# A change to a kernel

A Trainium2 kernel in Tile. Each change is traced through the code before it is run; then its result is given, and at the end why.

## The inputs

From the reference program:

~~~python
D_MODEL = 1024
BATCH = 1
SEQ = 2048
DEPTH = 1
D_MIX = D_MODEL
HEAD_DIM = 64
A_WIDTH = D_MIX // 4
A_BLOCKS = A_WIDTH // HEAD_DIM
A_BLOCK = HEAD_DIM
CONV_W = 4
LRU_C = 8.0
B_WIDTH = 3 * D_MIX // 8
B_HEADS = B_WIDTH // HEAD_DIM
B_DK = HEAD_DIM
B_DV = HEAD_DIM
B_FDIM = B_HEADS * B_DK
CHUNK = 64
C_WIDTH = D_MIX - A_WIDTH - B_WIDTH
C_HEADS = C_WIDTH // HEAD_DIM
C_HEAD = HEAD_DIM
C_LORA_W = 64
C_LORA_A = 64
C_LORA_G = 128
C_COLS = 3 * C_WIDTH + C_LORA_W + C_LORA_A + C_LORA_G
P_SIZES = (A_WIDTH, A_WIDTH, B_FDIM, B_FDIM, B_WIDTH, B_WIDTH, C_COLS)
P_WIDTH = 2 * A_WIDTH + 2 * B_FDIM + 2 * B_WIDTH + C_COLS
D_FF = -(-8 * D_MODEL // (3 * 256)) * 256
NORM_EPS = 1e-6
GN_EPS = 64e-5
kernel_name = 'hybrid_rglru_hgrn2_rwkv7_block'
_first_inputs = setup_inputs
_narrow_inputs = setup_inputs
~~~

The reference program's inputs, by name, type and shape:

~~~text
x: float32 [1, 2048, 1024]
c: float32 [1, 1024]
norm1_g: float32 [1, 1024]
norm2_g: float32 [1, 1024]
ada_w: float32 [1, 1024, 6144]
ada_b: float32 [1, 6144]
w_in: float32 [1, 1024, 3456]
conv_w: float32 [1, 4, 256]
conv_b: float32 [1, 256]
rg_w: float32 [1, 4, 64, 64]
rg_b: float32 [1, 256]
ig_w: float32 [1, 4, 64, 64]
ig_b: float32 [1, 256]
lru_lam: float32 [1, 256]
hgrn_lb: float32 [1, 384]
rwkv_mu: float32 [1, 1408]
rwkv_w0: float32 [1, 384]
rwkv_w_up: float32 [1, 64, 384]
rwkv_a0: float32 [1, 384]
rwkv_a_up: float32 [1, 64, 384]
rwkv_g_up: float32 [1, 128, 384]
rwkv_k_k: float32 [1, 384]
rwkv_k_a: float32 [1, 384]
rwkv_r_k: float32 [1, 6, 64]
rwkv_lnx_w: float32 [1, 384]
rwkv_lnx_b: float32 [1, 384]
mix_beta: float32 [1, 1024]
w_out: float32 [1, 1024, 1024]
ffn_w_gate: float32 [1, 1024, 2816]
ffn_w_up: float32 [1, 1024, 2816]
ffn_w_down: float32 [1, 2816, 1024]
final_g: float32 [1024]
~~~

## The kernel

This version passes the check below.

~~~python
from contextlib import contextmanager
import numpy as np
import concourse.bass as bass
import concourse.tile as tile
from concourse import mybir
from concourse._compat import with_exitstack
F = mybir.dt.float32
R = mybir.dt.float32r
I8 = mybir.dt.int8
AF = mybir.ActivationFunctionType
OP = mybir.AluOpType
PSUM = bass.MemoryType.PSUM
T = 2048
D = 1024
FF = 2816
TB = 512
KC = D // 128
NB = T // TB
NF = FF // 128
NIN = 27
NCH = TB // 64
NG = TB // 128
EPS = 1e-6
GN_EPS = 64e-5
DEC = 0.6065306597126334
PCOLS = {}
IN_ORDER = (25, 26, 19, 16, 22, 7, 4, 10, 13, 0, 2, 20, 17, 23, 8, 5, 11, 14, 1, 3, 21, 18, 24, 9, 6, 12, 15)
def _param_cols():
    n = 0
    for name, k in (("c", 8), ("n1", 8), ("n2", 8), ("ada_b", 48), ("conv_w", 8), ("conv_b", 2), ("rg_b", 2),
                    ("ig_b", 2), ("lam", 2), ("lb", 3), ("mu", 11), ("w0", 3), ("a0", 3), ("k_k", 3), ("k_a", 3),
                    ("r_k", 3), ("lnx_w", 3), ("lnx_b", 3), ("beta", 8), ("final_g", 8)):
        PCOLS[name] = (n, n + k)
        n += k
    return n
NPAR = _param_cols()
@with_exitstack
def hybrid_kernel(ctx, tc, x, par, ada_w, w_in, rgw, igw, w_up, a_up, g_up, w_out,
                  w_gate, w_upf, w_down, cst, msk, out):
    nc = tc.nc
    V, A, G, PE, SP = nc.vector, nc.scalar, nc.gpsimd, nc.tensor, nc.sync
    cp = ctx.enter_context(tc.tile_pool(name="cp", bufs=1))
    dp = ctx.enter_context(tc.tile_pool(name="dp", bufs=1))
    mp = ctx.enter_context(tc.tile_pool(name="mp", bufs=1))
    pp = ctx.enter_context(tc.tile_pool(name="pp", bufs=1, space=PSUM))
    clock = {"feed": 0, "mix": 1000000, "dense": 2000000}
    @contextmanager
    def level(name):
        outer = tc.cur_priority
        tc.cur_priority = clock[name]
        yield
        clock[name] = tc.cur_priority
        tc.cur_priority = outer
    def act(o, i, f=AF.Copy, **k):
        return A.activation(o, i, f, **k)
    def stt(o, a, s, b, op0, op1):
        return V.scalar_tensor_tensor(o, a, s, b, op0=op0, op1=op1)
    def ts(o, a, s1, s2, op0, op1):
        return V.tensor_scalar(o, a, s1, s2, op0=op0, op1=op1)
    NBUF = {"tr": 10, "th": 8}
    def tile_of(tag, dt=F):
        return mp.tile([128, 520], dt, name=tag, bufs=NBUF[tag])
    def tr_():
        return tile_of("tr")[:, 0:TB]
    def tr65_():
        return tile_of("tr").rearrange("p (c t) -> p c t", t=65)
    def th_():
        return tile_of("th")[:, 0:TB]
    def bank(tag, bufs):
        return pp.tile([128, 512], F, name=tag, bufs=bufs)
    def pm_():
        return bank("pm", 2)
    def ph_():
        return bank("ph", 2)
    def xs_():
        return dp.tile([128, TB], F, name="xs", bufs=11)
    def parts_():
        return dp.tile([128, TB], R, name="hh", bufs=16), dp.tile([128, TB], R, name="hl", bufs=16)
    P = cp.tile([128, NPAR], F, name="P")
    SP.dma_start(P, par)
    def pc(name, i=0):
        a, b = PCOLS[name]
        assert a + i < b
        return P[:, a + i:a + i + 1]
    def pcs(name):
        a, b = PCOLS[name]
        return P[:, a:b]
    C = mp.tile([128, 384 + 520], F, name="C")
    SP.dma_start(C, cst[:, 128:])
    ident = C[:, 0:128]
    cen = C[:, 128:256]
    gmask = C[:, 256:384]
    d0 = C[:, 384:904]
    M = mp.tile([128, 6, 64], I8, name="M")
    def raw_w(src):
        w = dp.tile([128, TB], F, name="wr", bufs=3)
        SP.dma_start(w[:, :src.shape[1]], src)
        return w
    V.tensor_copy(M.rearrange("p l t -> p (l t)"), raw_w(msk)[:, 0:384])
    cs = cp.tile([128, 8], F, name="cs")
    act(cs, pcs("c"), AF.Sigmoid)
    V.tensor_mul(cs, cs, pcs("c"))
    ab = PCOLS["ada_b"][0]
    Q = cp.tile([128, 80], F, name="Q")
    A1, B1 = Q[:, 64:72], Q[:, 72:80]
    aones = cp.tile([128, 128], R, name="aones")
    V.memset(aones.bitcast(F), 1.0)
    bones = cp.tile([128, 128], R, name="bones")
    V.tensor_copy(bones, raw_w(cst[:, 0:128])[:, 0:128])
    ones = cp.tile([128, 128], F, name="ones")
    V.memset(ones, 1.0)
    epsc = cp.tile([128, 3], F, name="epsc")
    V.memset(epsc[:, 0:1], EPS)
    V.memset(epsc[:, 1:2], GN_EPS)
    V.memset(epsc[:, 2:3], 1e-12)
    eps_n, eps_g, eps_k = epsc[:, 0:1], epsc[:, 1:2], epsc[:, 2:3]
    Q2 = cp.tile([128, 32], F, name="Q2")
    omu, nkk, oka, lb, olb = Q[:, 0:11], Q[:, 11:14], Q[:, 14:17], Q[:, 17:20], Q[:, 20:23]
    sp, nsp8, sp8 = Q[:, 24:26], Q[:, 26:28], Q[:, 28:30]
    s1, s2, s3 = Q[:, 32:35], Q[:, 35:38], Q[:, 38:41]
    A2, B2, G1, G2 = Q2[:, 0:8], Q2[:, 8:16], Q2[:, 16:24], Q2[:, 24:32]
    ts(omu, pcs("mu"), -1.0, 1.0, OP.mult, OP.add)
    ts(nkk, pcs("k_k"), -1.0, None, OP.mult, OP.bypass)
    ts(oka, pcs("k_a"), -1.0, 1.0, OP.mult, OP.add)
    V.tensor_sub(s1, pcs("lb"), pcs("lb"))
    act(s1, s1, AF.Exp)
    V.reciprocal(s2, s1)
    V.tensor_mul(s1, s1, s2)
    V.tensor_sub(lb, s1, s1)
    ts(olb, lb, -1.0, 1.0, OP.mult, OP.add)
    act(s1[:, 0:2], pcs("lam"), AF.Abs)
    act(s1[:, 0:2], s1[:, 0:2], AF.Exp, scale=-1.0)
    ts(s2[:, 0:2], s1[:, 0:2], 1.0, None, OP.add, OP.bypass)
    act(s3[:, 0:2], s2[:, 0:2], AF.Ln)
    ts(s2[:, 0:2], s2[:, 0:2], -1.0, None, OP.add, OP.bypass)
    ts(sp, s2[:, 0:2], 0.0, None, OP.is_equal, OP.bypass)
    V.tensor_add(s2[:, 0:2], s2[:, 0:2], sp)
    V.tensor_add(s3[:, 0:2], s3[:, 0:2], sp)
    V.reciprocal(s2[:, 0:2], s2[:, 0:2])
    V.tensor_mul(s3[:, 0:2], s3[:, 0:2], s2[:, 0:2])
    V.tensor_mul(s3[:, 0:2], s3[:, 0:2], s1[:, 0:2])
    ts(s2[:, 0:2], pcs("lam"), -1.0, 0.0, OP.mult, OP.max)
    V.tensor_add(sp, s2[:, 0:2], s3[:, 0:2])
    ts(nsp8, sp, -8.0, None, OP.mult, OP.bypass)
    ts(sp8, sp, 8.0, None, OP.mult, OP.bypass)
    wau = mp.tile([128, 384], F, name="wau")
    SP.dma_start(wau[0:64], w_up)
    SP.dma_start(wau[64:128], a_up)
    gup = mp.tile([128, 384], F, name="gup")
    SP.dma_start(gup, g_up)
    rgt = mp.tile([128, 2, 128], F, name="rgt")
    igt = mp.tile([128, 2, 128], F, name="igt")
    for j in range(2):
        SP.dma_start(rgt[:, j, :], rgw[j])
        SP.dma_start(igt[:, j, :], igw[j])
    ADA = {0: B1, 1: A1, 2: G1, 3: B2, 4: A2, 5: G2}
    def ada_tile(w, part, half, k):
        c = part * D + half * 512
        SP.dma_start(w, ada_w[k * 128:(k + 1) * 128, c:c + 512])
    def ada_products(p, w, k, start):
        for j in range(4):
            PE.matmul(p[:, j:j + 1], w[:, j * 128:(j + 1) * 128], cs[:, k:k + 1], start=(start and j == 0), stop=False,
                      skip_group_check=True)
    def ada_scale(part):
        if part in (1, 4):
            dst = ADA[part]
            stt(dst, dst, 1.0, pcs("n1" if part == 1 else "n2"), OP.add, OP.mult)
    def ada_first(part):
        p = ph_()
        for half in range(2):
            for k in range(KC):
                w = tile_of(("tr", "th")[k % 2])[:, 0:TB]
                ada_tile(w, part, half, k)
                ada_products(p[:, half * 4:half * 4 + 4], w, k, half == 0 and k == 0)
        o = ab + part * 8
        V.tensor_add(ADA[part], p[:, 0:8], P[:, o:o + 8])
        ada_scale(part)
    def ada_rest():
        for part in range(2, 6):
            dst, o = ADA[part], ab + part * 8
            for half in range(2):
                h = slice(half * 4, half * 4 + 4)
                with level("feed"):
                    acc = xs_()
                for k in range(KC):
                    with level("feed"):
                        w = dp.tile([128, TB], F, name="wr", bufs=3)
                        ada_tile(w, part, half, k)
                        if k:
                            stt(acc, w, cs[:, k:k + 1], acc, OP.mult, OP.add)
                        else:
                            ts(acc, w, cs[:, k:k + 1], None, OP.mult, OP.bypass)
                    yield
                with level("feed"):
                    p = bank("pd", 2)
                    for j in range(4):
                        PE.matmul(p[:, j:j + 1], acc[:, j * 128:(j + 1) * 128], ones[:, 0:1], start=(j == 0), stop=False,
                                  skip_group_check=True)
                    V.tensor_add(dst[:, h], p[:, 0:4], P[:, o:o + 8][:, h])
            with level("feed"):
                ada_scale(part)
    def split(src, hi, lo):
        act(hi, src)
        G.tensor_sub(lo, src, hi.bitcast(F))
    def split_v(src, hi, lo):
        act(hi, src)
        V.tensor_sub(lo, src, hi.bitcast(F))
    def load_w(src, fn):
        ws = []
        with level("feed"):
            for c in range(0, src.shape[1], TB):
                n = min(TB, src.shape[1] - c)
                w = raw_w(src[:, c:c + n])
                hi = dp.tile([128, TB], R, name="wh", bufs=4)
                lo = dp.tile([128, TB], R, name="wl", bufs=4)
                fn(w[:, :n], hi[:, :n], lo[:, :n])
                ws.append((hi, lo))
        return ws
    def project(h, ws):
        p = bank("pd", 2)
        n, tot = 0, 3 * len(h)
        with level("dense"):
            for k, (hh, hl) in enumerate(h):
                wh, wl = ws[k // 4]
                c = slice((k % 4) * 128, (k % 4 + 1) * 128)
                for a, b in ((wh, hh), (wh, hl), (wl, hh)):
                    PE.matmul(p, a[:, c], b, start=(n == 0), stop=(n == tot - 1))
                    n += 1
        return p
    def blocksum(src, p, tag):
        hi = tile_of(tag, R)[:, 0:TB]
        lo = tile_of(tag, R)[:, 0:TB]
        split_v(src, hi, lo)
        PE.matmul(p, bones, hi, start=True, stop=False)
        PE.matmul(p, bones, lo, start=False, stop=True)
        return p
    def rsqrt_of(r, p, scale, eps):
        act(r, p, AF.Ln, scale=scale, bias=eps)
        act(r, r, AF.Exp, scale=-0.5)
        return r
    def square_sum(s, t):
        q = xs_()
        act(q, t, AF.Square)
        if s is None:
            return q
        V.tensor_add(s, s, q)
        return s
    def rstd_of(s):
        hi, lo = parts_()
        split_v(s, hi, lo)
        p = bank("pd", 2)
        PE.matmul(p, aones, hi, start=True, stop=False)
        PE.matmul(p, aones, lo, start=False, stop=True)
        r = dp.tile([128, TB], F, name="rstd", bufs=2)
        return rsqrt_of(r, p, 1.0 / D, eps_n)
    def load_x(src, b, k):
        t = xs_()
        SP.dma_start(t, src[k, :, b * TB:(b + 1) * TB])
        return t
    def make_h(xt, rs, gain, shift, keep):
        hs = []
        for k in range(KC):
            t = xs_() if keep else xt[k]
            V.tensor_mul(t, xt[k], rs)
            act(t, t, AF.Identity, scale=gain[:, k:k + 1], bias=shift[:, k:k + 1])
            h = parts_()
            split(t, *h)
            hs.append(h)
        return hs
    pcar = cp.tile([128, 11], F, name="pcar")
    V.memset(pcar, 0.0)
    Hc = cp.tile([128, 3, 64], F, name="Hc")
    V.memset(Hc, 0.0)
    pd = tc.dram_tile([NIN, 128, T], F, name="pd")
    yd = tc.dram_tile([KC, 128, T], F, name="yd")
    def load_p(t, c, b):
        SP.dma_start(t, pd[c, :, b * TB:(b + 1) * TB])
        return t
    def shifted(b, i, t):
        p = tile_of("tr")
        V.tensor_copy(p[:, 7:8], pcar[:, i:i + 1])
        load_p(p[:, 8:520], 16 + i, b)
        V.tensor_copy(pcar[:, i:i + 1], p[:, 519:520])
        act(t, p[:, 8:520], AF.Copy, scale=omu[:, i:i + 1])
        stt(t, p[:, 7:519], pc("mu", i), t, OP.mult, OP.add)
        return t
    def lora(b):
        t1 = mp.tile([128, TB], F, name="l1", bufs=1)
        shifted(b, 9, t1)
        act(t1[0:64], t1[0:64], AF.Tanh)
        t2 = mp.tile([128, TB], F, name="l2", bufs=1)
        shifted(b, 10, t2)
        act(t2, t2, AF.Sigmoid)
        return t1, t2
    HD = ((slice(0, 64), slice(64, 128)), (slice(64, 128), slice(0, 64)))
    def after(i, j):
        tc.add_manual_dep(i.ins, j.ins.name,
                          mybir.DependencyInfo(mybir.DependencyClass.NoSync, mybir.DependencyReason.DATA),
                          reason="a whole-array product between two row tiles")
    def c64(t):
        return t.rearrange("p (c t) -> p c t", t=64)
    def rwkv(b, pr, lr):
        cols = slice(pr * 128, (pr + 1) * 128)
        l1, l2 = lr
        k = shifted(b, 3 + pr, tr_())
        pz = pm_()
        PE.matmul(pz, wau[0:64, cols], l1[0:64], start=True, stop=True)
        sc = tr65_()
        V.memset(sc[:, :, 0:1], 0.0)
        act(sc[:, :, 1:65], c64(pz), AF.Sigmoid, bias=pc("w0", pr))
        pz = pm_()
        PE.matmul(pz, wau[64:128, cols], l1[64:128], start=True, stop=True)
        a = tr_()
        act(a, pz, AF.Sigmoid, bias=pc("a0", pr))
        cum = tr65_()
        V.tensor_tensor_scan(cum.rearrange("p c t -> p (c t)"), d0, sc.rearrange("p c t -> p (c t)"), 0.0,
                             op0=OP.mult, op1=OP.add)
        E = tr65_()
        act(E, cum, AF.Exp, scale=-DEC)
        Ei = tr_()
        act(c64(Ei), cum[:, :, 1:65], AF.Exp, scale=DEC)
        sq = tr_()
        act(sq, k, AF.Square, scale=pc("k_k", pr))
        rn = rsqrt_of(sq, blocksum(sq, pm_(), "tr"), 1.0, eps_k)
        kap = tr_()
        stt(kap, k, nkk[:, pr:pr + 1], rn, OP.mult, OP.mult)
        KG = mp.tile([128, 2, NCH, 128], F, name="KG", bufs=1)
        BK = mp.tile([128, NCH, 128], F, name="BK", bufs=1)
        GB = mp.tile([128, NCH, 128], F, name="GB", bufs=1)
        VS = mp.tile([128, 2, NCH, 64], F, name="VS", bufs=1)
        for e in range(2):
            s, o = HD[e]
            V.tensor_mul(KG[s, e, :, 0:64], c64(kap)[s], E[s, :, 0:64])
        stt(kap, kap, -1.0, a, OP.mult, OP.mult)
        for e in range(2):
            s, o = HD[e]
            V.tensor_mul(BK[s, :, e * 64:e * 64 + 64], c64(kap)[s], c64(Ei)[s])
        ts(a, a, pc("k_a", pr), oka[:, pr:pr + 1], OP.mult, OP.add)
        V.tensor_mul(k, k, a)
        for e in range(2):
            s, o = HD[e]
            V.tensor_mul(BK[s, :, 64 - e * 64:128 - e * 64], c64(k)[s], c64(Ei)[s])
        r = shifted(b, pr, tr_())
        for e in range(2):
            s, o = HD[e]
            V.tensor_mul(KG[s, e, :, 64:128], c64(r)[s], E[s, :, 1:65])
        we = mp.tile([128, NCH], F, name="we", bufs=2)
        V.tensor_copy(we, E[:, :, 64])
        stt(r, r, pc("r_k", pr), k, OP.mult, OP.mult)
        v = shifted(b, 6 + pr, tr_())
        pb = blocksum(r, pm_(), "tr")
        p = pm_()
        for g in range(NG):
            PE.matmul(p[:, g * 128:(g + 1) * 128], v[:, g * 128:(g + 1) * 128], cen, start=True, stop=True)
        p4 = p.rearrange("p (g v) -> p g v", v=128)
        for e in range(2):
            s, o = HD[e]
            for par in range(2):
                src = p4[par * 64:par * 64 + 64, :, e * 64:e * 64 + 64]
                if e:
                    V.tensor_copy(VS[o, e, par:NCH:2, :], src)
                else:
                    act(VS[o, e, par:NCH:2, :], src)
        bonus = v
        V.tensor_mul(bonus, v, pb)
        for q in range(0, NCH, 4):
            for e in range(2):
                s, o = HD[e]
                p = pm_()
                for c in range(q, q + 4):
                    PE.matmul(p[:, (c - q) * 128:(c - q + 1) * 128], BK[s, c, :], KG[s, e, c, :], start=True, stop=True)
                pv = p.rearrange("p (c t) -> p c t", t=128)
                V.tensor_mul(GB[s, q:q + 4, :], pv[s], gmask[s, None, :].to_broadcast([64, 4, 128]))
                V.tensor_mul(KG[o, e, q:q + 4, :], pv[o], gmask[o, None, :].to_broadcast([64, 4, 128]))
        for q in range(0, NCH, 4):
            p = pm_()
            for c in range(q, q + 4):
                PE.transpose(p[:, (c - q) * 128:(c - q + 1) * 128], BK[:, c, :], ident)
            act(BK[:, q:q + 4, :], p.rearrange("p (c t) -> p c t", t=128))
        nd = tc.dram_tile([128, NCH, 64], F, name=f"nd{b}_{pr}")
        SP.dma_start(nd, GB[:, :, 0:64])
        NL = mp.tile([32, 32, 32], F, name="NL", bufs=1)
        for blk in range(4):
            b2 = blk % 2
            SP.dma_start(NL[blk * NCH:(blk + 1) * NCH],
                         nd[32 * blk:32 * blk + 32, :, 32 * b2:32 * b2 + 32].rearrange("j c i -> c j i"))
        V.memset(NL.rearrange("p a b -> p (a b)")[:, 0:1024:33], 1.0)
        for j in range(1, 31):
            n = 31 - j
            tmp = mp.tile([32, 240], F, name="ftmp", bufs=1)
            tv = tmp[:, :n * j].rearrange("p (c i) -> p c i", i=n)
            V.tensor_mul(tv, NL[:, 0:j, j:j + 1].to_broadcast([32, j, n]),
                         NL[:, j:j + 1, j + 1:32].to_broadcast([32, j, n]))
            V.tensor_add(NL[:, 0:j, j + 1:32], NL[:, 0:j, j + 1:32], tv)
        xd = tc.dram_tile([32, 32, 32], F, name=f"xd{b}_{pr}")
        SP.dma_start(xd, NL)
        for blk in range(4):
            b2 = blk % 2
            SP.dma_start(GB[32 * blk:32 * blk + 32, :, 32 * b2:32 * b2 + 32],
                         xd[blk * NCH:(blk + 1) * NCH].rearrange("l c i -> c l i"))
        XT = tr_().rearrange("p (two c t) -> p two c t", two=2, t=32)
        X1, TTt = XT[:, 0], XT[:, 1]
        for e in range(2):
            lo, up = slice(64 * e, 64 * e + 32), slice(64 * e + 32, 64 * e + 64)
            for c in range(NCH):
                V.transpose(X1[lo, c, :], GB[lo, c, 0:32])
            p = pm_()
            pv = p.rearrange("p (c t) -> p c t", t=64)
            for c in range(NCH):
                PE.matmul(pv[up, c, 0:32], GB[lo, c, 32:64], X1[lo, c, :], start=True, stop=True)
            V.tensor_copy(TTt[up], pv[up, :, 0:32])
            p = pm_()
            pv = p.rearrange("p (c t) -> p c t", t=64)
            for c in range(NCH):
                PE.matmul(pv[lo, c, 0:32], TTt[up, c, :], GB[up, c, 32:64], start=True, stop=True)
            V.tensor_copy(GB[lo, :, 32:64], pv[lo, :, 0:32])
        for e in range(2):
            s, o = HD[e]
            V.tensor_copy(VS[s, e, 0, :], Hc[s, pr, :])
        py = bank("py", 1)
        for c in range(NCH):
            pcn = pp.tile([128, 3, 64], F, name="pc", bufs=1)
            for e in range(2):
                s, o = HD[e]
                PE.matmul(pcn[s, 0, :], KG[:, e, c, 0:64], VS[:, e, c, :], start=True, stop=True)
            hw = mp.tile([128, 64], F, name="hw", bufs=2)
            w = we[:, c:c + 1]
            for e in range(2):
                s, o = HD[e]
                act(hw[s], VS[s, e, c, :], AF.Copy, scale=w[s])
            rs = mp.tile([128, 64], F, name="rs", bufs=2)
            V.tensor_copy(rs, pcn[:, 0, :])
            prev = None
            for e in range(2):
                s, o = HD[e]
                i1 = PE.matmul(pcn[s, 1, :], GB[s, c, 0:64], rs[s], start=True, stop=True)
                if prev is not None:
                    after(i1, prev)
                prev = PE.matmul(py[s, c * 64:c * 64 + 64], VS[:, e, c, :], KG[:, e, c, 64:128], start=(c == 0),
                                 stop=False, skip_group_check=True)
                after(prev, i1)
            V.tensor_copy(VS[0:64, 0, c, :], pcn[0:64, 1, :])
            V.tensor_copy(VS[64:128, 1, c, :], pcn[64:128, 1, :])
            last = None
            for e in range(2):
                s, o = HD[e]
                i1 = PE.matmul(py[s, c * 64:c * 64 + 64], VS[s, e, c, :], GB[s, c, 64:128], start=False, stop=True,
                               skip_group_check=True)
                i2 = PE.matmul(pcn[s, 2, :], BK[:, c, e * 64:e * 64 + 64], VS[:, e, c, :], start=True, stop=True)
                after(i2, i1)
                if last is not None:
                    after(i1, last)
                last = i2
            for e in range(2):
                s, o = HD[e]
                dst = VS[s, e, c + 1, :] if c + 1 < NCH else Hc[s, pr, :]
                stt(dst, pcn[s, 2, :], w[s], hw[s], OP.mult, OP.add)
        y = tr_()
        act(y, py)
        sq = tr_()
        act(sq, y, AF.Square)
        rn = rsqrt_of(sq, blocksum(sq, pm_(), "tr"), 1.0 / 64, eps_g)
        V.tensor_mul(y, y, rn)
        ts(y, y, pc("lnx_w", pr), pc("lnx_b", pr), OP.mult, OP.add)
        V.tensor_add(y, y, bonus)
        pg = pm_()
        PE.matmul(pg, gup[:, cols], l2, start=True, stop=True)
        stt(y, pg, pc("beta", 5 + pr), y, OP.mult, OP.mult)
        SP.dma_start(yd[5 + pr, :, b * TB:(b + 1) * TB], y)
    Sc = cp.tile([128, 3, 64], F, name="Sc")
    V.memset(Sc, 0.0)
    def hgrn(b, pr):
        p = load_p(th_(), 7 + pr, b)
        f = th_()
        act(f, p, AF.Sigmoid)
        k = th_()
        act(k, p, AF.Sigmoid, scale=-1.0)
        ts(f, f, olb[:, pr:pr + 1], lb[:, pr:pr + 1], OP.mult, OP.add)
        ts(k, k, olb[:, pr:pr + 1], None, OP.mult, OP.bypass)
        p = load_p(th_(), 4 + pr, b)
        q = th_()
        stt(q, p, 0.125, f, OP.mult, OP.mult)
        qk = th_()
        stt(qk, p, 0.125, k, OP.mult, OP.mult)
        v = load_p(th_(), 10 + pr, b)
        pb = blocksum(qk, ph_(), "th")
        od = qk
        V.tensor_mul(od, v, pb)
        VS = mp.tile([128, 2, NCH, 64], F, name="VS2", bufs=1)
        AQ = mp.tile([128, 2, NCH, 64], F, name="AQ", bufs=1)
        p = ph_()
        for g in range(NG):
            PE.transpose(p[:, g * 128:(g + 1) * 128], v[:, g * 128:(g + 1) * 128], ident)
        p4 = p.rearrange("p (g v) -> p g v", v=128)
        for e in range(2):
            s, o = HD[e]
            for par in range(2):
                act(VS[o, e, par:NCH:2, :], p4[par * 64:par * 64 + 64, :, e * 64:e * 64 + 64])
        dl = th_()
        dv, off = f, 0
        for l in range(6):
            for e in range(2):
                s, o = HD[e]
                p = ph_()
                for c in range(NCH):
                    cc = slice(c * 64, c * 64 + 64)
                    PE.matmul(p[o, cc], k[s, cc], q[s, cc], start=True, stop=True)
                if l == 0:
                    V.memset(AQ[o, e], 0.0)
                V.copy_predicated(AQ[o, e], M[o, None, l, :].to_broadcast([64, NCH, 64]), c64(p)[o])
            w = 1 << l
            nb = TB // (2 * w)
            qv = q.rearrange("p (n two w) -> p n two w", two=2, w=w)
            kv = k.rearrange("p (n two w) -> p n two w", two=2, w=w)
            ev = dv.rearrange("p (n two) -> p n two", two=2)
            V.tensor_mul(qv[:, :, 1, :], qv[:, :, 1, :], ev[:, :, 0:1].to_broadcast([128, nb, w]))
            G.tensor_mul(kv[:, :, 0, :], kv[:, :, 0, :], ev[:, :, 1:2].to_broadcast([128, nb, w]))
            nd = dl[:, off:off + nb]
            G.tensor_mul(nd, ev[:, :, 0], ev[:, :, 1])
            dv, off = nd, off + nb
        for e in range(2):
            s, o = HD[e]
            act(AQ[s, e], c64(q)[s])
        KT = c64(th_())
        p = ph_()
        for g in range(NG):
            PE.transpose(p[:, g * 128:(g + 1) * 128], k[:, g * 128:(g + 1) * 128], ident)
        p4 = p.rearrange("p (g v) -> p g v", v=128)
        for e in range(2):
            s, o = HD[e]
            for par in range(2):
                act(KT[o, par:NCH:2, :], p4[par * 64:par * 64 + 64, :, e * 64:e * 64 + 64])
        for e in range(2):
            s, o = HD[e]
            p = ph_()
            for c in range(NCH):
                PE.matmul(p[s, c * 64:c * 64 + 64], KT[o, c, :], VS[o, e, c, :], start=True, stop=True)
            V.tensor_copy(VS[s, e, 0, :], Sc[s, pr, :])
            for c in range(NCH):
                dst = VS[s, e, c + 1, :] if c + 1 < NCH else Sc[s, pr, :]
                stt(dst, VS[s, e, c, :], dv[s, c:c + 1], p[s, c * 64:c * 64 + 64], OP.mult, OP.add)
        po = ph_()
        for e in range(2):
            s, o = HD[e]
            for c in range(NCH):
                PE.matmul(po[s, c * 64:c * 64 + 64], VS[:, e, c, :], AQ[:, e, c, :], start=True, stop=True)
        V.tensor_add(od, od, po)
        sq = th_()
        act(sq, od, AF.Square)
        rn = rsqrt_of(sq, blocksum(sq, ph_(), "th"), 1.0 / 64, eps_n)
        V.tensor_mul(od, od, rn)
        p = load_p(th_(), 13 + pr, b)
        sg = th_()
        act(sg, p, AF.Sigmoid)
        V.tensor_mul(sg, p, sg)
        stt(od, od, pc("beta", 2 + pr), sg, OP.mult, OP.mult)
        SP.dma_start(yd[2 + pr, :, b * TB:(b + 1) * TB], od)
    ccar = cp.tile([128, 2, 3], F, name="ccar")
    V.memset(ccar, 0.0)
    hcar = cp.tile([128, 2], F, name="hcar")
    V.memset(hcar, 0.0)
    def rglru(b, j):
        up = tile_of("th")
        V.tensor_copy(up[:, 5:8], ccar[:, j, :])
        load_p(up[:, 8:520], j, b)
        V.tensor_copy(ccar[:, j, :], up[:, 517:520])
        up = up[:, 5:520]
        u = th_()
        ts(u, up[:, 0:TB], pc("conv_w", j), pc("conv_b", j), OP.mult, OP.add)
        for i in range(1, 4):
            stt(u, up[:, i:i + TB], pc("conv_w", 2 * i + j), u, OP.mult, OP.add)
        p = ph_()
        PE.matmul(p, rgt[:, j, :], u, start=True, stop=True)
        r = th_()
        act(r, p, AF.Sigmoid, bias=pc("rg_b", j))
        p = ph_()
        PE.matmul(p, igt[:, j, :], u, start=True, stop=True)
        i_ = th_()
        act(i_, p, AF.Sigmoid, bias=pc("ig_b", j))
        V.tensor_mul(u, u, i_)
        th = i_
        act(th, r, AF.Tanh, scale=sp8[:, j:j + 1])
        a = th_()
        act(a, r, AF.Exp, scale=nsp8[:, j:j + 1])
        act(r, a, AF.Square)
        stt(th, r, 1.0, th, OP.add, OP.mult)
        act(th, th, AF.Sqrt)
        if b == 0:
            V.memset(th[:, 0:1], 1.0)
        V.tensor_mul(u, u, th)
        y = th_()
        V.tensor_tensor_scan(y, a, u, hcar[:, j:j + 1], op0=OP.mult, op1=OP.add)
        V.tensor_copy(hcar[:, j:j + 1], y[:, TB - 1:TB])
        p = load_p(th_(), 2 + j, b)
        g = th_()
        act(g, p, AF.Square)
        ts(g, g, 0.044715, 1.0, OP.mult, OP.add)
        V.tensor_mul(g, p, g)
        act(g, g, AF.Sigmoid, scale=1.5957691216057308)
        V.tensor_mul(g, p, g)
        V.tensor_mul(y, y, g)
        sq = th_()
        act(sq, y, AF.Square)
        rn = rsqrt_of(sq, blocksum(sq, ph_(), "th"), 1.0 / 64, eps_n)
        stt(y, y, pc("beta", j), rn, OP.mult, OP.mult)
        SP.dma_start(yd[j, :, b * TB:(b + 1) * TB], y)
    def norm1(b):
        xt, s = [], None
        for k in range(KC):
            xt.append(load_x(x, b, k))
            s = square_sum(s, xt[-1])
        return make_h(xt, rstd_of(s), A1, B1, False)
    def w_in_products(bs, hs, extra):
        for n, c in enumerate(IN_ORDER):
            ws = load_w(w_in[c], split)
            for i, b in enumerate(bs):
                p = project(hs[i], ws)
                with level("feed"):
                    t = xs_()
                    if (n + i) % 2:
                        act(t, p)
                    else:
                        V.tensor_copy(t, p)
                    SP.dma_start(pd[c, :, b * TB:(b + 1) * TB], t)
                next(extra, None)
    def mixers(b):
        with level("mix"):
            lr = lora(b)
            rwkv(b, 0, lr)
            hgrn(b, 0)
            rglru(b, 0)
            rwkv(b, 1, lr)
            hgrn(b, 1)
            rglru(b, 1)
            rwkv(b, 2, lr)
            hgrn(b, 2)
    def load_y(b):
        ys = []
        for k in range(KC):
            t = load_x(yd, b, k)
            y = parts_()
            split(t, *y)
            ys.append(y)
        return ys
    def w_out_products(b, ys):
        x1, s = [], None
        for d in range(KC):
            ws = load_w(w_out[d], split_v)
            t = load_x(x, b, d)
            p = project(ys, ws)
            stt(t, p, G1[:, d:d + 1], t, OP.mult, OP.add)
            s = square_sum(s, t)
            x1.append(t)
        return x1, rstd_of(s)
    def ffn_up(h, f):
        p = project(h, load_w(w_gate[f], split_v))
        t = xs_()
        act(t, p, AF.Silu)
        p = project(h, load_w(w_upf[f], split_v))
        V.tensor_mul(t, p, t)
        g = parts_()
        split(t, *g)
        return g
    def ffn(b, x1, rs):
        h = make_h(x1, rs, A2, B2, True)
        gs, s, ys = [], None, None
        for f0 in range(0, NF, 4):
            n = min(4, NF - f0)
            while len(gs) < min(f0 + n + (2 if f0 + n + 2 >= NF else 1), NF):
                gs.append(ffn_up(h, len(gs)))
            if len(gs) == NF and ys is None and b + 1 < NB:
                ys = load_y(b + 1)
            for d in range(KC):
                p = project(gs[f0:f0 + n], load_w(w_down[d][:, f0 * 128:(f0 + n) * 128], split_v))
                stt(x1[d], p, G2[:, d:d + 1], x1[d], OP.mult, OP.add)
                if f0 + n == NF:
                    s = square_sum(s, x1[d])
        rs = rstd_of(s)
        for d in range(KC):
            stt(x1[d], x1[d], pc("final_g", d), rs, OP.mult, OP.mult)
            SP.dma_start(out[d, :, b * TB:(b + 1) * TB], x1[d])
        return ys
    with level("feed"):
        ada_first(1)
        ada_first(0)
    extra = ada_rest()
    for b0 in range(0, NB, 2):
        bs = range(b0, min(b0 + 2, NB))
        with level("feed"):
            hs = [norm1(b) for b in bs]
        w_in_products(bs, hs, extra)
    for _ in extra:
        pass
    mixers(0)
    ys = load_y(0)
    for b in range(NB):
        if b + 1 < NB:
            mixers(b + 1)
        with level("feed"):
            ys = ffn(b, *w_out_products(b, ys))
def _arrays(inputs):
    f = {k: np.asarray(v) for k, v in inputs.items()}
    cols = {"c": f["c"], "n1": f["norm1_g"], "n2": f["norm2_g"], "ada_b": f["ada_b"], "conv_w": f["conv_w"],
            "conv_b": f["conv_b"], "rg_b": f["rg_b"], "ig_b": f["ig_b"], "lam": f["lru_lam"], "lb": f["hgrn_lb"],
            "mu": f["rwkv_mu"], "w0": f["rwkv_w0"], "a0": f["rwkv_a0"], "k_k": f["rwkv_k_k"], "k_a": f["rwkv_k_a"],
            "r_k": f["rwkv_r_k"], "lnx_w": f["rwkv_lnx_w"], "lnx_b": f["rwkv_lnx_b"], "beta": f["mix_beta"],
            "final_g": f["final_g"]}
    par = np.concatenate([cols[n].reshape(-1, 128) for n in PCOLS], axis=0).T
    def chunks(w):
        k, n = w.shape
        return w.reshape(k // 128, 128, n // 128, 128).transpose(2, 1, 0, 3).reshape(n // 128, 128, k)
    def diag(w):
        o = np.zeros((2, 128, 128), w.dtype)
        for j in range(2):
            o[j, :64, :64] = w[2 * j]
            o[j, 64:, 64:] = w[2 * j + 1]
        return o
    cst = np.zeros((128, 512 + 520), np.float32)
    i = np.arange(128)
    same = (i[:, None] // 64 == i[None, :] // 64).astype(np.float32)
    cst[:, 128:256] = np.eye(128)
    cst[:, 0:128] = same
    cst[:, 256:384] = np.eye(128) - same / 64
    s, t = (i % 64)[:, None], np.arange(64)[None, :]
    cst[:, 384:448] = s < t
    cst[:, 448:512] = s <= t
    cst[:, 512:] = (np.arange(520) % 65 != 0)[None, :]
    msk = np.stack([((s < t) & (((s ^ t) >> l) == 1)) for l in range(6)], axis=1).reshape(128, 384).astype(np.float32)
    a = {"x": f["x"][0].T.reshape(KC, 128, T), "par": par, "ada_w": f["ada_w"][0],
         "w_in": chunks(f["w_in"][0]), "rgw": diag(f["rg_w"][0]), "igw": diag(f["ig_w"][0]),
         "w_up": f["rwkv_w_up"][0], "a_up": f["rwkv_a_up"][0], "g_up": f["rwkv_g_up"][0], "w_out": chunks(f["w_out"][0]),
         "w_gate": chunks(f["ffn_w_gate"][0]), "w_upf": chunks(f["ffn_w_up"][0]), "w_down": chunks(f["ffn_w_down"][0]),
         "cst": cst, "msk": msk}
    return {k: np.ascontiguousarray(v) for k, v in a.items()}
def kernel(**inputs):
    import concourse.bacc as bacc
    from concourse.bass_utils import run_bass_kernel_spmd
    nc = bacc.Bacc("TRN2", target_bir_lowering=False, num_devices=1)
    arrays = {f"in_{k}": v for k, v in _arrays(inputs).items()}
    args = [nc.dram_tensor(k, v.shape, mybir.dt.from_np(v.dtype), kind="ExternalInput").ap()
            for k, v in arrays.items()]
    args.append(nc.dram_tensor("out", (KC, 128, T), F, kind="ExternalOutput").ap())
    with tile.TileContext(nc) as tc:
        hybrid_kernel(tc, *args)
    r = run_bass_kernel_spmd(nc, [arrays], core_ids=[0])
    return np.ascontiguousarray(r.results[0]["out"].reshape(D, T).T).reshape(1, T, D)
~~~

## The check

Each version is built for the chip and then run in the instruction-level simulator with its race detector on. The run must end, and the outputs must be finite and agree with the reference within bounds. A version can fail by a data race, a semaphore race, a deadlock, NaN or inf, wrong values, a read of memory that it has not written, or a refusal by the build. The simulator fills memory that was never written with NaN and refuses most reads of bytes that still belong to an earlier tile. Tile gives a tile its slot at its first write; tiles of one tag take their slots in the order in which the code first writes them, while other ready work may be reordered; a deadlock over slots is found when the kernel is built.

## Change 1, to the kernel above

~~~diff
--- before.py
+++ after.py
@@ -1,4 +1,5 @@
 from contextlib import contextmanager
+from itertools import zip_longest
 import numpy as np
 import concourse.bass as bass
 import concourse.tile as tile
@@ -157,26 +158,26 @@
     def ada_tile(w, part, half, k):
         c = part * D + half * 512
         SP.dma_start(w, ada_w[k * 128:(k + 1) * 128, c:c + 512])
-    def ada_products(p, w, k, start):
-        for j in range(4):
-            PE.matmul(p[:, j:j + 1], w[:, j * 128:(j + 1) * 128], cs[:, k:k + 1], start=(start and j == 0), stop=False,
-                      skip_group_check=True)
     def ada_scale(part):
         if part in (1, 4):
             dst = ADA[part]
             stt(dst, dst, 1.0, pcs("n1" if part == 1 else "n2"), OP.add, OP.mult)
-    def ada_first(part):
+    def ada_pe(part):
         p = ph_()
         for half in range(2):
             for k in range(KC):
-                w = tile_of(("tr", "th")[k % 2])[:, 0:TB]
+                w = tr_()
                 ada_tile(w, part, half, k)
-                ada_products(p[:, half * 4:half * 4 + 4], w, k, half == 0 and k == 0)
+                for j in range(4):
+                    c = half * 4 + j
+                    PE.matmul(p[:, c:c + 1], w[:, j * 128:(j + 1) * 128], cs[:, k:k + 1],
+                              start=(k == 0 and c == 0), stop=False, skip_group_check=True)
+                yield
         o = ab + part * 8
         V.tensor_add(ADA[part], p[:, 0:8], P[:, o:o + 8])
         ada_scale(part)
-    def ada_rest():
-        for part in range(2, 6):
+    def ada_dve(parts, tile):
+        for part in parts:
             dst, o = ADA[part], ab + part * 8
             for half in range(2):
                 h = slice(half * 4, half * 4 + 4)
@@ -184,7 +185,7 @@
                     acc = xs_()
                 for k in range(KC):
                     with level("feed"):
-                        w = dp.tile([128, TB], F, name="wr", bufs=3)
+                        w = tile()
                         ada_tile(w, part, half, k)
                         if k:
                             stt(acc, w, cs[:, k:k + 1], acc, OP.mult, OP.add)
@@ -205,14 +206,15 @@
     def split_v(src, hi, lo):
         act(hi, src)
         V.tensor_sub(lo, src, hi.bitcast(F))
+    def w_parts():
+        return dp.tile([128, TB], R, name="wh", bufs=4), dp.tile([128, TB], R, name="wl", bufs=4)
     def load_w(src, fn):
         ws = []
         with level("feed"):
             for c in range(0, src.shape[1], TB):
                 n = min(TB, src.shape[1] - c)
                 w = raw_w(src[:, c:c + n])
-                hi = dp.tile([128, TB], R, name="wh", bufs=4)
-                lo = dp.tile([128, TB], R, name="wl", bufs=4)
+                hi, lo = w_parts()
                 fn(w[:, :n], hi[:, :n], lo[:, :n])
                 ws.append((hi, lo))
         return ws
@@ -246,7 +248,7 @@
         V.tensor_add(s, s, q)
         return s
     def rstd_of(s):
-        hi, lo = parts_()
+        hi, lo = w_parts()
         split_v(s, hi, lo)
         p = bank("pd", 2)
         PE.matmul(p, aones, hi, start=True, stop=False)
@@ -257,15 +259,20 @@
         t = xs_()
         SP.dma_start(t, src[k, :, b * TB:(b + 1) * TB])
         return t
-    def make_h(xt, rs, gain, shift, keep):
+    def x_stats(b):
+        s = None
+        for k in range(KC):
+            s = square_sum(s, load_x(x, b, k))
+        return rstd_of(s)
+    def make_h(xt, rs, gain, shift):
         hs = []
         for k in range(KC):
-            t = xs_() if keep else xt[k]
-            V.tensor_mul(t, xt[k], rs)
-            act(t, t, AF.Identity, scale=gain[:, k:k + 1], bias=shift[:, k:k + 1])
-            h = parts_()
-            split(t, *h)
-            hs.append(h)
+            t = xs_()
+            stt(t, xt(k), gain[:, k:k + 1], rs, OP.mult, OP.mult)
+            hi, lo = parts_()
+            act(hi, t, AF.Identity, bias=shift[:, k:k + 1])
+            stt(lo, t, shift[:, k:k + 1], hi.bitcast(F), OP.add, OP.subtract)
+            hs.append((hi, lo))
         return hs
     pcar = cp.tile([128, 11], F, name="pcar")
     V.memset(pcar, 0.0)
@@ -604,12 +611,8 @@
         rn = rsqrt_of(sq, blocksum(sq, ph_(), "th"), 1.0 / 64, eps_n)
         stt(y, y, pc("beta", j), rn, OP.mult, OP.mult)
         SP.dma_start(yd[j, :, b * TB:(b + 1) * TB], y)
-    def norm1(b):
-        xt, s = [], None
-        for k in range(KC):
-            xt.append(load_x(x, b, k))
-            s = square_sum(s, xt[-1])
-        return make_h(xt, rstd_of(s), A1, B1, False)
+    def norm1(b, rs):
+        return make_h(lambda k: load_x(x, b, k), rs, A1, B1)
     def w_in_products(bs, hs, extra):
         for n, c in enumerate(IN_ORDER):
             ws = load_w(w_in[c], split)
@@ -623,6 +626,10 @@
                         V.tensor_copy(t, p)
                     SP.dma_start(pd[c, :, b * TB:(b + 1) * TB], t)
                 next(extra, None)
+            if n == len(IN_ORDER) - 8:
+                with level("feed"):
+                    for b in range(bs[-1] + 1, min(bs[-1] + 3, NB)):
+                        RS[b] = x_stats(b)
     def mixers(b):
         with level("mix"):
             lr = lora(b)
@@ -662,7 +669,7 @@
         split(t, *g)
         return g
     def ffn(b, x1, rs):
-        h = make_h(x1, rs, A2, B2, True)
+        h = make_h(lambda k: x1[k], rs, A2, B2)
         gs, s, ys = [], None, None
         for f0 in range(0, NF, 4):
             n = min(4, NF - f0)
@@ -680,14 +687,17 @@
             stt(x1[d], x1[d], pc("final_g", d), rs, OP.mult, OP.mult)
             SP.dma_start(out[d, :, b * TB:(b + 1) * TB], x1[d])
         return ys
+    RS = {}
     with level("feed"):
-        ada_first(1)
-        ada_first(0)
-    extra = ada_rest()
+        for _ in zip_longest(ada_pe(1), ada_dve((0,), th_)):
+            pass
+        for b in range(min(2, NB)):
+            RS[b] = x_stats(b)
+    extra = ada_dve(range(2, 6), lambda: dp.tile([128, TB], F, name="wr", bufs=3))
     for b0 in range(0, NB, 2):
         bs = range(b0, min(b0 + 2, NB))
         with level("feed"):
-            hs = [norm1(b) for b in bs]
+            hs = [norm1(b, RS.pop(b)) for b in bs]
         w_in_products(bs, hs, extra)
     for _ in extra:
         pass
~~~

### Trace

1. The hunks in order:
 - An import of `zip_longest`.
 - `ada_products` goes. `ada_first` becomes the generator `ada_pe`, with tag tr for weights and a ph bank, columns 0-7.
 - `ada_rest` becomes `ada_dve(parts, tile)`, with tag th or wr for weights, xs for `acc`, and a pd bank.
 - `w_parts` (wh, wl, 4 each) is used by `load_w` and now by `rstd_of`, which used hh/hl.
 - `x_stats` is new (xs, wh/wl, pd, rstd).
 - `make_h` loses `keep`, takes a function `xt(k)`, and computes with two `stt` and one `act`.
 - `norm1(b, rs)` reloads x.
 - `w_in_products` calls `x_stats` for the next pair at n = 19.
 - `ffn` passes a lambda. The top level holds `RS`, interleaves the two generators, and pops `RS`.

2. Names and Python. `ada_first`, `ada_rest` and `ada_products` have no remaining caller. Both `make_h` callers are updated. The parameter `tile` hides the module only inside `ada_dve`, whose other tiles come from `xs_` and `bank`. `RS` is bound in `hybrid_kernel` before `w_in_products` is called, so the closure finds it. `bs` is a `range`, so `bs[-1]` works.

3. `ada_pe(1)`: does the accumulation in the ph bank start properly? `start=(k == 0 and c == 0)` is true once, at half 0, k 0, j 0. The Trainium skill's PSUM page says `first_mm` clears the bits of the whole 2 KiB bank over the written quadrants, and a later write without it overwrites where the bit is clear and adds where it is set. So columns 1-3 at k=0 overwrite, columns 4-7 overwrite at half 1, k 0, and k=1..7 add. No other start reaches that bank: the interleaved generator's products go to a pd tile, which is another bank. The add reads columns 0-7 only, all written.

4. `zip_longest` run by hand. `ada_pe` yields 16 times; `ada_dve((0,), th_)` yields 16 times.
 - First trip: tr tile and four products; then `acc`, th tile, `ts(acc, ...)`.
 - Trip 9: `ada_dve` finishes half 0 with four products into pd and the add into `B1[:, 0:4]`, then begins a new `acc`.
 - Trip 17: `ada_pe` adds and scales A1; `ada_dve` writes `B1[:, 4:8]`.

 `zip_longest` runs both to exhaustion, so A1 (Q 64:72) and B1 (Q 72:80) are whole before `norm1`. Each weight tile has all 512 columns written by its DMA. Slots are 10 tr and 8 th, and each tile is released after its own products or its own `stt`, so nothing waits on a later tile. The nested `level("feed")` only rewinds priorities; no yield sits inside such a block.

5. `make_h` arithmetic. `stt(t, xt(k), gain, rs, mult, mult)` gives x·gain·rs. `act(hi, t, Identity, bias=shift)` gives the rounded t + shift, and `stt(lo, t, shift, hi.bitcast(F), OP.add, OP.subtract)` gives (t + shift) - hi. The sum hi + lo is the former value up to rounding. Is each operand legal? All SBUF operands start at partition 0, so VectorE's cross-quadrant condition does not arise. Scalars are fp32 [128,1]. `lo` as a float32r VectorE output and `hi.bitcast(F)` as a VectorE input match `split_v`. GpSimd's subtraction moves to VectorE, and Tile draws the waits.

6. xs in `norm1`: `t = xs_()` is called before `load_x`, but a slot comes at first write, and x is written first by its DMA. Per k only x and t are live, plus one `acc`. The old form held eight xt with a sum and a square. The reloaded x is an input that nothing writes. In `ffn`, x1 holds 8, and t is a ninth of 11; the `w_out` sum and square are already consumed.

7. `x_stats` at n = 19. Twenty trips of two blocks have called `next(extra)` 40 times, which is five halves of eight yields: the generator rests after the last k of half 5. Its `acc` is live, and its product into pd is traced only at call 41, after the project of n=20. Could the 32 xs tiles of two `x_stats` calls need that `acc`'s slot? With fixed rotation through 11, the twelfth xs would wait on `acc`, whose pd tile comes after those of `x_stats`, closing a cycle. But Tile takes slots from a free pool, and the passing `ffn` already keeps eight x1 tiles through more than 11 later xs tiles of the same tag. With one held, ten remain; `x_stats` needs sum, x and square at once. The cycle does not form.

8. wh/wl in `rstd_of`. At n = 19, wh order is: n=18 (2), n=19 (2), `x_stats(2)` (1), `x_stats(3)` (1), n=20 (2). The fifth waits for n=18's projects to release; these need pd banks evacuated by t copies, which come earlier in xs order. No edge runs backward. In `w_out_products` the final pair follows d=7's two pairs, whose project has been traced; in `ffn` likewise after the last `w_down`. Both halves are [128,512] and wholly written before the `aones` products.

9. rstd, 2 slots. `RS[0]` and `RS[1]` are read by the first `norm1` pair, traced before n = 19. `x_stats(2)` and `(3)` take the next two; the second pair pops them before its projects. In that pair `range(4, 4)` is empty. Then `w_out_products` and `ffn` each take one, and their reads are traced before a third is needed. The longest-lived pair has no competitor between production and pop.

10. hh/hl, 16 slots. The two blocks' hs take exactly 16 pairs. `rstd_of` no longer draws there, so pressure falls. The second pair's tiles wait on the first pair's projects, all traced earlier. In `ffn`, h takes 8 after ys (8), whose products precede; gs follow as before.

11. pd banks (2). `x_stats` takes one each, released by the `Ln` read on ScalarE. `ada_dve`'s tile is written and read within one resumption, so no open group spans a yield. The part-0 pd tiles are finished before `x_stats(0)` starts.

12. Weighing. No fault stands on any schedule. The riskiest new access is `x_stats` at n = 19 taking xs slots while `acc` waits for a later product; the free pool with ten slots left and only three needed closes it. `RS` lifetimes and the new `make_h` arithmetic also hold. The forecast is a pass, with the remaining doubt on slot scheduling.

Verdict before the run: it passes the check (chance of passing: 86 in 100).

### Result

The version passed the check.

## Why change 1 passed

A near version deadlocked:

~~~text
DeadlockException: Deadlock detected!
Tile wr_2281 (needed by I-2282, InstDMACopy from kernel.py::159) is waiting for a slot of tag 'wr' (without tag= or offset=, a tile's tag is its name) of pool 'dp' (bufs=3); all of that tag's slots are held by wr_2176, wr_2207, wr_2250.
Tile AQ_7531 (needed by I-7551, InstMemset from kernel.py::514) is waiting for a slot of tag 'AQ' (without tag= or offset=, a tile's tag is its name) of pool 'mp' (bufs=1); all of that tag's slots are held by AQ_6738.
[cut]
~~~

From that version to this one:

~~~diff
--- before.py
+++ after.py
@@ -1,3 +1,4 @@
 from contextlib import contextmanager
+from itertools import zip_longest
 import numpy as np
 import concourse.bass as bass
@@ -206,4 +207,6 @@
         act(hi, src)
         V.tensor_sub(lo, src, hi.bitcast(F))
+    def w_parts():
+        return dp.tile([128, TB], R, name="wh", bufs=4), dp.tile([128, TB], R, name="wl", bufs=4)
     def load_w(src, fn):
         ws = []
@@ -212,6 +215,5 @@
                 n = min(TB, src.shape[1] - c)
                 w = raw_w(src[:, c:c + n])
-                hi = dp.tile([128, TB], R, name="wh", bufs=4)
-                lo = dp.tile([128, TB], R, name="wl", bufs=4)
+                hi, lo = w_parts()
                 fn(w[:, :n], hi[:, :n], lo[:, :n])
                 ws.append((hi, lo))
@@ -247,5 +249,5 @@
         return s
     def rstd_of(s):
-        hi, lo = parts_()
+        hi, lo = w_parts()
         split_v(s, hi, lo)
         p = bank("pd", 2)
@@ -688,5 +690,5 @@
     RS = {}
     with level("feed"):
-        for _ in zip(ada_pe(1), ada_dve((0,), th_)):
+        for _ in zip_longest(ada_pe(1), ada_dve((0,), th_)):
             pass
         for b in range(min(2, NB)):
~~~

The place most likely to break is the call `RS[b] = x_stats(b)` after IN_ORDER position 19 of the first pair. `make_h` has then taken all 16 `hh`/`hl` pairs (eight each for two blocks), and every `project` up to position 26 still reads them.

The near version's `rstd_of` said `hi, lo = parts_()`. Its pair could get a slot only after position 26. Its `pd` tile is written by products of that pair, and tiles of one tag are first written in code order, so position 20's `pd` tile waits behind it. Position 26 then waits on the statistic and the statistic on position 26.

The message fits. `wr_2281`, which the DMA in `ada_tile` would fill, finds all three `wr` slots held; the spacing of the four numbers, 31, 43 and 31, is that of `ada_dve`'s weight tiles at successive `next(extra, None)` calls (43 where a `load_w` lies between). They likely wait on an `acc` whose first write stands, in `xs` order, behind the copy out of position 20's stalled project. The `AQ` entry is likely downstream. The message does not print the `hh` entry.

`hi, lo = w_parts()` breaks the cycle: a `wh`/`wl` pair is freed by projects already traced. The other repaired line, `zip` to `zip_longest`, concerns a separate fault: `zip` stops when `ada_pe(1)` ends, before `ada_dve` writes `B1[:, 4:8]`, but it holds no slot and so does not make this deadlock. The kernel before the change used `parts_()` safely, because in `norm1` the statistic ran before its own block's eight pairs, with at most eight of the 16 held by pairs whose readers were still to be traced. The deciding rule, first writes in tag order with slots freed after the last reader, is Tile's; the slot counts come from the code.

The trace in hindsight. The forecast was right. Step 10 decided it: it found that two blocks take exactly 16 pairs and that `rstd_of` no longer draws there, though it wrote only that "pressure falls" and did not follow the cycle through `pd`. Step 8 supplied the other half, that the fifth `wh` tile waits only on earlier projects. Step 12 instead ranked the `xs` slots held beside `acc` as riskiest; the pass settles, for the build and the simulator, that those slots suffice. Step 7 rested on the free pool, which Tile's slot allocation supports. A chip run was not run.

To carry over. When a statistic or other helper is moved into a loop whose operands already fill a tag, count that tag's live tiles at the new place, and check whether the helper's later tiles, such as its PSUM bank, stand in tag order before the readers that would free them.
